# A change to a kernel

A Trainium2 kernel in raw Bass. Each change is traced through the code before it is run; then its result is given, and at the end why.

## The inputs

From the reference program:

~~~python
D_MODEL = 1024
BATCH = 1
SEQ = 256
DEPTH = 2
N_A = DEPTH // 2
N_B = DEPTH - N_A
D_FF = 2816
LRU_WIDTH = D_MODEL
LRU_BLOCKS = 4
LRU_BW = LRU_WIDTH // LRU_BLOCKS
CONV_W = 4
LRU_C = 8.0
N_HEADS = 16
HEAD_DIM = 64
D_ATTN = N_HEADS * HEAD_DIM
Q_BLOCK = 128
EPS = 1e-6
GRID_W = 64
CTX_LEN = 256
FOUR_GROUPS = 4
FOUR_GC = D_MODEL // 8
FOUR_WIDTH = FOUR_GROUPS * FOUR_GC
NA_HEADS = 8
NA_HEAD_DIM = D_MODEL // 16
NA_WIDTH = NA_HEADS * NA_HEAD_DIM
NA_WIN_ROWS = 8
NA_WIN_COLS = 16
POOL_SIZES = (2, 4, 8, 16)
POOL_GC = D_MODEL // len(POOL_SIZES)
MLP_HIDDEN = 4 * D_MODEL
N_MOD = 6
RMS_EPS = 1e-6
N_EVEN = (DEPTH + 1) // 2
N_ODD = DEPTH // 2
_drawn_inputs = setup_inputs
def setup_inputs(seed=0):
    out = dict(first_inputs(seed))
    for name, value in second_inputs(seed + 1).items():
        if name != "x":
            out[name + "_2"] = value
    return out
def setup_inputs(seed=0):
    import zlib
    import numpy as np
    out = dict(_drawn_inputs(seed))
    spreads = {}
    factors = {'ffn1_norm': 8.0,
     'mix_norm': 4.568,
     'a_b_r': 8.0,
     'a_b_i': 8.0,
     'kv_norm': 5.112,
     'k_norm': 8.0,
     'q_norm': 8.0,
     'ffn2_norm': 8.0,
     'norm1_g_2': 7.466,
     'norm2_g_2': 14.7,
     'q_norm_g_2': 24.853,
     'k_norm_g_2': 8.0,
     'rpb_2': 64.0,
     'pool_scale_2': 28.168}
    for name, (base, spread) in spreads.items():
        noise = np.random.default_rng([zlib.crc32(name.encode()), seed]).standard_normal(out[name].shape)
        drawn = base * np.exp(spread * noise) if base else spread * noise
        out[name] = __import__('jax').numpy.asarray(drawn.astype(out[name].dtype))
    for name, factor in factors.items():
        out[name] = (out[name] * factor).astype(out[name].dtype)
    return out
~~~

## The kernel

This version passes the check below. Parts that the changes do not touch are left out, as marked.

~~~python
from contextlib import ExitStack
import numpy as np
from concourse import bass, mybir
F32 = mybir.dt.float32
F32R = mybir.dt.float32r
ALU = mybir.AluOpType
ACT = mybir.ActivationFunctionType
AX_X = mybir.AxisListType.X
P = 128
D = 1024
T = 256
NC = D // P
# ... lines 13 to 17 left out
HD = 64
EPS = 1e-6
NMOD = 6
BIG = -1e30
UNIT = 1024
RING = 8
# ... lines 24 to 26 left out
GROUPS = [(0, 0), (0, 1), (0, 4), (0, 5), (0, 2), (0, 3), (0, 6), (0, 7), (0, 8), (0, 9), (0, 10), (0, 11)]
GROUPS += [(1, _n) for _n in range(12)]
HOME = {"ffn0": range(0, 4), "ffn1": range(4, 8), "ffn2": range(8, 13), "ffn3": range(13, 18), "mlp0": range(18, 22),
        "mlp1": range(22, 24)}
CTX_GROUPS = [[0, 1], [4, 5]]
MODS_AT = {"ffn0": [0] * 6 + [1] * 16, "ffn1": [0] * 6 + [1] * 16, "ffn2": [0] * 4 + [1, 1, 2, 1, 2, 1] + [1] * 12,
# ... lines 33 to 46 left out
PHASES = [("ffn0", 0), ("rec", 8), ("gates", 12), ("wout", 8), ("ffn1", 0),
# ... lines 48 to 55 left out
assert UNITS % RING == 0
# ... lines 57 to 76 left out
assert WHOLE[0] % 2 == 0 and DVE_HI - RING not in MOD_UNIT
# ... lines 78 to 80 left out
SMALL = ["ffn1_0", "ffn1_1", "mix_0", "mix_1", "kv", "ffn2_0", "ffn2_1", "n1_0", "n1_1", "n2_0", "n2_1",
# ... lines 82 to 87 left out
NSMALL = COL["kg"] + 4
CC = {"ident": 0, "ones": 128, "tri": 256, "stick": 384, "colmask": 768}
NCONST = CC["colmask"] + HD
# ... lines 91 to 93 left out
TY = {n: NC * i for i, n in enumerate(["cond", "cond2", "negabs", "e", "den", "q", "q2", "poly", "sp4", "nsp4", "relu",
                                       "G1", "Gc", "G2", "H1", "H2", "Gp", "s", "na", "na_rest", "tok", "tok_scale", "s_third", "s_one", "brh", "bih", "kcol", "kh", "kh1", "kh2", "kh3",
                                       "ky", "ky1", "ky2", "ky3"])}
OPS = {n: i for i, n in enumerate("ffn0 mix0 y ffn1 kv ffn2 mix1 att ffn3 even mixed mlp0 pool mlp1".split())}
ACC = {n: i for i, n in enumerate("ffn0 rec gate wout ffn1 k v ffn2 q wo ffn3 k2 fq2 v2 woe mlp0 pool mlp1".split())}
RD = {n: i for i, n in enumerate("ffn0 rec gate wout ffn1 k v ffn2 wo ffn3 k2 fq2 v2 woe mlp0 pool mlp1".split())}
NORMS = "start ffn0 wout ffn1 ctx ffn2 wo ffn3 woe pool".split()
NRM = {n: i for i, n in enumerate(NORMS)}
NORM_BANK = {n: 0 for n in ("start", "wout", "ctx", "wo", "ffn3", "woe", "pool")}
PE_SUMS = ["ffn3"]
POOL_SUMS = {"ctx": 0}
DVE_SUMS = {n: i for i, n in enumerate(n for n in NORMS if n not in PE_SUMS and n not in POOL_SUMS)}
ROOTS = {n: i for i, n in enumerate(n for n in NORMS if n != "ffn2")}
TS = T + 2
FRONT = {n: i for i, n in enumerate(["wout", "ffn2", "woe", "pool"])}
KCOL = 300
POOL_REACH = [1, 2, 4, 8]
CTX_FROM = 10
ATT_PUMP = [AT["wo"] + 4, AT["wo"] + 6] + [AT["ffn3"] + _g for _g in range(6)]
ATT_LO = [AT["wo"] + _n for _n in (2, 2, 3, 5, 7, 9, 11, 13)]
SUM_HALVES = 3
PLAIN = 4
WIDE = 7
TOKENS = MLS - 2
UP_BANK = [4, 5, 7, 6] + [4 + 2 * (_j % 2) for _j in range(PLAIN, FFS)]
NA_PUMP = [AT["woe"] + _n for _n in (3, 3, 4, 5, 6, 7, 8, 9)]
GATE_UNITS = [AT["gates"] + _n for _n in (0, 1, 2, 4, 8, 9, 10, 11)]
R_UNITS = [AT["gates"] + _n for _n in (3, 6)]
I_UNITS = [AT["gates"] + _n for _n in (5, 7)]
FFN_AT = {f"ffn{_n}": _n for _n in range(4)}
TURN_ORDER = (0, 2, 1, 3)
TURN_AT = {"ffn0": 0, "ffn1": 1, "ffn2": 2, "ffn3": 3, "mlp0": 4, "mlp1": 5}
FF_TOKENS = FFS - 3
STEPS = {"ffn0": 0, "ffn1": FFS, "ffn2": 2 * FFS, "ffn3": 3 * FFS, "mlp0": 4 * FFS, "mlp1": 4 * FFS + MLS}
class Signals:
    def __init__(self, sem):
        self.params_in = sem("params_in")
# ... lines 131 to 136 stand in the diff
        self.poolmat_in = sem("poolmat_in")
        self.out_done = sem("out_done")
        self.hi_ready = sem("hi_ready")
        self.first_unit_in = sem("first_unit_in")
        self.lo_ready = sem("lo_ready")
        self.unit_used = sem("unit_used")
        self.operand_hi = sem("operand_hi")
        self.operand_ready = sem("operand_ready")
        self.acc_ready = sem("acc_ready")
        self.acc_read = sem("acc_read")
        self.sq_ready = sem("sq_ready")
        self.pool_sum = sem("pool_sum")
        self.ctx_ssq = sem("ctx_ssq")
        self.ssq_ready = sem("ssq_ready")
        self.ms_psum = sem("ms_psum")
        self.ms_ready = sem("ms_ready")
        self.root_ready = sem("root_ready")
        self.up_ready = sem("up_ready")
        self.up_scaled = sem("up_scaled")
        self.up_copied = sem("up_copied")
        self.both_full = sem("both_full")
        self.both_hi = sem("both_hi")
        self.both_lo = sem("both_lo")
        self.tok_sums = sem("tok_sums")
        self.front_updated = sem("front_updated")
        self.zeros_set = sem("zeros_set")
        self.sums_copied = sem("sums_copied")
        self.up_added = sem("up_added")
        self.gated = sem("gated")
        self.relu_done = sem("relu_done")
        self.shift_hi = sem("shift_hi")
        self.shift_lo = sem("shift_lo")
        self.hid_f32 = sem("hid_f32")
        self.first_down = sem("first_down")
        self.hid_hi_ready = sem("hid_hi_ready")
        self.hid_ready = sem("hid_ready")
        self.cond_silu = sem("cond_silu")
# ... lines 174 to 180 left out
        self.lam_abs = sem("lam_abs")
        self.lam_exp = sem("lam_exp")
# ... lines 183 to 275 left out
def build(nc, stream, x_in, ctx_in, small, consts, late, poolmat, tab, out):
    with ExitStack() as es:
        def sb(name, cols, dt=F32):
            return es.enter_context(nc.sbuf_tensor(name, [P, cols], dt))
        raw = sb("raw", RING * UNIT)
        w_hi = sb("w_hi", RING * UNIT, F32R)
        w_lo = sb("w_lo", RING * UNIT, F32R)
        x_t = sb("x", NC * T)
# ... lines 284 to 288 left out
        prm = sb("prm", NSMALL)
        cst = sb("cst", NCONST)
# ... lines 291 to 297 left out
        x = x_t[:, :].rearrange("p (k t) -> p k t", k=NC)
# ... lines 299 to 306 left out
        tok_home = {"ffn0": buf[2][:, :].rearrange("p (k t) -> p k t", k=4), "ffn1": buf[2][:, :].rearrange("p (k t) -> p k t", k=4), "ffn2": buf[3][:, :].rearrange("p (k t) -> p k t", k=4), "ffn3": buf[2][:, :].rearrange("p (k t) -> p k t", k=4),
# ... lines 308 to 318 left out
        whole = [buf5[:, 0:UNIT], buf5[:, UNIT:2 * UNIT]]
# ... lines 320 to 330 left out
        sp_slots = [buf5[:, 0:n_att], buf5[:, n_att:2 * n_att], nrm[:, 0:n_att]]
        q_tok = [[buf[0][:, 1024:1536], buf[0][:, 1536:2048]], [buf5[:, 1536:2048], buf[3][:, 1536:2048]]]
        eps_ms = buf[4][:, 1536:1792]
        na_slots = [buf5[:, 0:512], buf5[:, 512:1024], nrm[:, 0:512], nrm[:, 512:1024]]
        sp_hi, sp_lo = hid_hi_t[:, 0:n_att], hid_lo_t[:, 0:n_att]
        sp_hif = hid_hi_t[:, 0:n_att].bitcast(F32)
        sum_mats = hid_hi_t[:, n_att:n_att + 2 * P]
        ones_r, tri_r = sum_mats[:, 0:P], sum_mats[:, P:2 * P]
        ident, ones, tri = (cst[:, CC[n]:CC[n] + P] for n in ("ident", "ones", "tri"))
        stick = cst[:, CC["stick"]:CC["stick"] + STICK]
        colmask = cst[:, CC["colmask"]:CC["colmask"] + HD]
        def ck(t, k=NC):
            return t[:, :].rearrange("p (k t) -> p k t", k=k)
        def col(name, k=0, n=1):
            return prm[:, COL[name] + k:COL[name] + k + n]
        def ty(name, k=0, n=1):
            return tiny[:, TY[name] + k:TY[name] + k + n]
        def part(l, n, k=None, c=0):
            if k is None:
                return mod[:, l, NC * n:NC * (n + 1), c]
            return mod[:, l, NC * n + k, c:c + 1]
        def u_lo(k, t0=0, t1=None):
            t1 = t0 + T if t1 is None else t1
            at = 0 if t0 < T else 2 * T
            return u_all[:, k, at + t0:at + t1]
        def half(b):
            return slice(b * 512, (b + 1) * 512)
        def bank2(b):
            return psum[:, b, :].rearrange("p (k t) -> p k t", k=2)
        def over2(row):
# ... lines 361 to 366 stand in the diff
        block = es.enter_context(nc.Block())
# ... lines 368 to 384 stand in the diff
                    load(slot, stream[i * (RING // 2) + slot])
            sp.wait_ge(S.out_done, 5 * 16)
        @block.gpsimd
        def _(pool):
            gp = nc.gpsimd
            def sum_squares(n):
                m = POOL_SUMS[NORMS[n]]
                for b in range(1, 4):
                    pool.wait_ge(S.sq_ready, 4 * n + b + 1)
                    if b > 1:
                        pool.wait_ge(S.pool_sum, 3 * m + b - 1)
                    a = buf[4][:, half(0)]
                    gp.tensor_tensor(a, a, buf[4][:, half(b)], ALU.add).then_inc(S.pool_sum, 1)
                pool.wait_ge(S.pool_sum, 3 * m + 3)
                gp.tensor_tensor(buf[4][:, 0:T], buf[4][:, 0:T], buf[4][:, T:2 * T], ALU.add).then_inc(S.ctx_ssq, 1)
            def group_sum(acc, done, count, dst, landed, landings):
                gp.partition_all_reduce(mod_row[:, :], acc, P, bass.bass_isa.ReduceOp.add).then_inc(done, 1)
                pool.wait_ge(done, count)
                pool.dma_start(dst, mod_row[0:1, :].rearrange("o (p m) -> o p m", m=4)).then_inc(landed, 16)
                pool.wait_ge(landed, 16 * landings)
            def softplus_lo(g):
                if g > SUM_HALVES:
                    pool.wait_ge(S.cum_ready, g)
                pool.wait_ge(S.sp_hi, g - SUM_HALVES + 1)
                gp.tensor_tensor(sp_lo, sp_slots[g % 3], sp_hif, ALU.subtract).then_inc(S.sp_lo, 1)
            def last_unit(g):
                return max(c for c, (group, _) in MOD_UNIT.items() if group == g)
            def sum_groups(name):
                for g in HOME[name]:
                    l, at = GROUPS[g][0], 4 * GROUPS[g][1]
                    pool.wait_ge(S.lo_ready, last_unit(g) + 1)
                    group_sum(mod_acc[MOD_ACC[g]], S.mod_summed, g + 1, mod[:, l, at:at + 4, 0], S.mod_in, g + 1)
                    for f in range(2):
                        if g == CTX_GROUPS[f][-1]:
                            for n in range(2):
                                at = 4 * GROUPS[CTX_GROUPS[f][n]][1]
                                group_sum(ctx_acc[n], S.ctx_summed, 2 * f + n + 1, mod[:, 0, at:at + 4, 1], S.ctx_mod_in, 2 * f + n + 1)
            pool.wait_ge(S.hi_ready, 4)
            pool.dma_start(cst[:, CC["tri"]:], consts[:, CC["tri"]:]).then_inc(S.mixer_consts_in, 16)
            for n, name in enumerate(NORMS):
                if name == "ffn0":
                    sum_groups("ffn0")
                    pool.wait_ge(S.conv_tap, 2 * (CONV - 1) * 4)
                    pool.dma_start(buf5[:, 0:2 * UNIT], stream[WHOLE[0] // 2]).then_inc(S.whole_in, 16)
                if name == "ctx":
                    pool.wait_ge(S.acc_ready, 4 * ACC["wout"] + 4)
                    pool.dma_start(buf[3][:, :], ctx_in).then_inc(S.ctx_in, 16)
                    sum_groups("ffn1")
                if name == "woe":
                    sum_groups("ffn2")
                    for g in range(SUM_HALVES, NC):
                        softplus_lo(g)
                    sum_groups("ffn3")
                    pool.wait_ge(S.acc_ready, 4 * ACC["ffn3"] + 4)
                    pool.dma_start(buf5[:, 0:NLATE], late).then_inc(S.late_in, 16)
                    pool.dma_start(buf[2][:, 0:TABW], tab[0]).then_inc(tab_in[0], 16)
                    pool.wait_ge(S.mixed_lo, 4)
                    pool.dma_start(buf[4][:, 0:TABW], tab[1]).then_inc(tab_in[1], 16)
                if name == "pool":
                    pool.wait_ge(S.na_max, 16)
                    pool.dma_start(buf[2][:, :], poolmat).then_inc(S.poolmat_in, 16)
                    sum_groups("mlp0")
                if name in POOL_SUMS:
                    sum_squares(n)
            sum_groups("mlp1")
        @block.scalar
        def _(act):
            sc = nc.scalar
            nxt = [0]
            def split_hi(c):
                if c in MOD_UNIT or c in WHOLE or c == DVE_HI:
                    return
                slot = c % RING
# ... lines 458 to 464 stand in the diff
                u = slice(slot * UNIT, (slot + 1) * UNIT)
                sc.activation(w_hi[:, u], raw[:, u], ACT.Copy).then_inc(S.hi_ready, 1)
            def pump_to(last):
                while nxt[0] <= min(last, UNITS - 1):
                    split_hi(nxt[0])
                    nxt[0] += 1
            def pump_one(last):
                if nxt[0] <= min(last, UNITS - 1):
                    split_hi(nxt[0])
# ... lines 474 to 481 stand in the diff
                if k == 0 and name in FRONT:
                    act.wait_ge(S.front_updated, FRONT[name] + 1)
                else:
                    x_updated(name, k // 2)
            def square(n, src, b):
                if b == 0 and n:
                    act.wait_ge(S.ms_psum, n)
                sc.activation(buf[4][:, half(b)], src[:, half(b)], ACT.Square).then_inc(S.sq_ready, 1)
            def root(name):
                act.wait_ge(S.ms_ready, NRM[name] + 1)
                sc.activation(root_t[:, 0:T], ms[:, 0:T], ACT.Sqrt).then_inc(S.root_ready, 1)
            def gain_operand(gain, name, norm=True, early=0, t0=0):
                for b in range(4):
                    for k in (2 * b, 2 * b + 1):
                        column_updated(name, k)
                        sc.activation(u_hi[:, k, t0:t0 + T], x[:, k, :], ACT.Identity, scale=col(gain, k))\
                          .then_inc(S.operand_hi, 1)
                    if norm:
                        square(NRM[name], x_t, b)
                pump_to(early - 1)
                if norm and name in ROOTS:
                    root(name)
            def norm_only(name, early=0):
                for b in range(4):
                    x_updated(name, b)
                    square(NRM[name], x_t, b)
                pump_to(early - 1)
                root(name)
            def normed_operand(n, shift):
                for k in range(NC):
# ... lines 512 to 518 left out
            def swiglu(name):
# ... lines 520 to 533 left out
                for j in range(FFS - 2):
                    hidden(j, unit_at(name, "down", j) if j >= 2 else 0)
                    pump_to(c0 + RING + j if j < 2 else unit_at(name, "down", j))
# ... lines 537 to 553 left out
            def mlp_operand(name, gain, b):
                mlp_hi(name, gain, b)
                square(NRM[name], x_t, b)
            def sqrelu(name):
# ... lines 558 to 560 left out
                def pumped(j):
                    return min(unit_at(name, "up", j + 1) + 1 + RING + int(MODS_AT[name][j + 1] > 0), last - 1 - 2 * (j == MLS - 2)) if j + 1 < MLS else last - 1
# ... lines 563 to 579 left out
                    act.wait_ge(S.both_full, NC * m + k + 1)
                    sc.activation(m_both[:, k, 0:T], ck(buf[3])[:, k, :], ACT.Identity, bias=part(m, 3, k)).then_inc(S.both_hi, 1)
                relu(0)
                relu(1)
                hi(0)
                pump_to(c0 + RING - 1)
                relu(2)
                hi(1)
                pump_to(c0 + 9)
                hi(2)
                pump_to(pumped(2))
                for j in range(3, MLS):
                    (relu if j < WIDE else copy_sums)(j)
                    if j < MLS - 2:
                        pump_one(pumped(j))
                    hi(j)
                    if j == MLS - 2:
                        for i in range(4):
                            copy_tokens(name, i)
                    pump_to(pumped(j))
                    if j < 5:
                        for k in range(4 * j - 12, 4 * j - 8):
                            both_hi(k)
                    if name == "mlp0" and j == 8:
                        sc.activation(ps_hi, part(1, 0).unsqueeze(2).broadcast_to([P, NC, 2]), ACT.Copy)\
                          .then_inc(S.pool_shift_hi, 1)
            def first_hi(b):
                x_updated("start", b)
                for k in (2 * b, 2 * b + 1):
                    sc.activation(u_hi[:, k, 0:T], x[:, k, :], ACT.Identity, scale=col("ffn1_0", k))\
# ... lines 610 to 622 stand in the diff
            swiglu("ffn0")
            gain_operand("mix_0", "ffn0", early=AT["rec"] + AHEAD)
            pump_to(AT["gates"] + 6)
            xc = ck(buf[0])
            act.wait_ge(S.mod_summed, HOME["ffn0"][-1] + 1)
            act.wait_ge(S.ctx_summed, 2)
            for b in range(4):
                act.wait_ge(S.acc_read, 4 * RD["rec"] + b + 1)
                for k in (2 * b, 2 * b + 1):
                    sc.activation(xc[:, k, :], pad[:, k, 0:T], ACT.Identity, bias=col("cb", k), scale=col("cw0", k))\
                      .then_inc(S.conv_first, 1)
            r, ig, tn = ck(buf[2]), ck(buf[3]), ck(buf[4])
            def xc_hi(b):
                act.wait_ge(S.conv_tap, 2 * (CONV - 1) * (b + 1))
                sc.activation(u_hi[:, 2 * b:2 * b + 2, T:2 * T], xc[:, 2 * b:2 * b + 2, :], ACT.Copy)\
                  .then_inc(S.xc_hi, 1)
            def r_gate(n):
                if n == 0:
                    act.wait_ge(S.lam_ready, 4)
                act.wait_ge(S.r_ready, n + 1)
                for k in (2 * n, 2 * n + 1):
                    sc.activation(r[:, k, :], bank2(n)[:, k % 2, :], ACT.Tanh, bias=ty("brh", k), scale=0.5).then_inc(S.r_read, 1)
            def i_gate(n):
                act.wait_ge(S.i_ready, n + 1)
                for k in (2 * n, 2 * n + 1):
                    sc.activation(ig[:, k, :], bank2(n)[:, k % 2, :], ACT.Tanh, bias=ty("bih", k), scale=0.5).then_inc(S.i_read, 1)
            def r_tanh(n):
                if n == 0:
                    act.wait_ge(S.ms_psum, NRM["ffn0"] + 1)
                act.wait_ge(S.r_read, 2 * n + 2)
                for k in (2 * n, 2 * n + 1):
                    sc.activation(tn[:, k, :], r[:, k, :], ACT.Tanh, bias=ty("sp4", k), scale=ty("sp4", k)).then_inc(S.lru_tanh, 1)
            def decay(n):
                act.wait_ge(S.lru_tanh, 2 * n + 2)
                for k in (2 * n, 2 * n + 1):
                    sc.activation(r[:, k, :], r[:, k, :], ACT.Exp, bias=ty("nsp4", k), scale=ty("nsp4", k)).then_inc(S.lru_decay, 1)
# ... lines 659 to 740 left out
            def q_roots(h):
# ... lines 742 to 745 left out
                sc.activation(root, root, ACT.Exp, scale=0.5).then_inc(S.q_root, 1)
# ... lines 747 to 762 left out
            def decay_rest(g):
                d = sp_slots[g % 3]
                act.wait_ge(S.z_abs, g + 1)
                sc.activation(d, d, ACT.Exp, scale=-1.0).then_inc(S.e_ready, 1)
# ... lines 767 to 779 left out
            def weights(g):
                act.wait_ge(S.w_arg, g + 1)
                z = z_slots[g % 4]
                sc.activation(z, z, ACT.Exp).then_inc(S.w_ready, 1)
# ... lines 784 to 868 left out
            def na_exp(i):
                act.wait_ge(S.na_max, i + 1)
                e, a = na_slots[i % 4], 4 * (i % 4)
                sc.activation(e, e, ACT.Exp, bias=ty("na", a + 1), scale=-1.0, accum_out=ty("na", a + 2)).then_inc(S.na_e, 1)
# ... lines 873 to 910 left out
            for b in range(4):
# ... lines 912 to 914 left out
                sc.activation(buf[4][:, half(b)], x_t[:, half(b)], ACT.Square).then_inc(S.tok_sq, 1)
# ... lines 916 to 923 left out
            mlp_hi("pool", "H2", 0)
            for b in range(4):
                if b < 3:
                    mlp_hi("pool", "H2", b + 1)
                square(NRM["pool"], x_t, b)
            pump_to(AT["mlp1"] + AHEAD + 1)
            root("pool")
            sqrelu("mlp1")
            for b in range(3):
                act.wait_ge(S.acc_read, 4 * RD["mlp1"] + 2 * b + 2)
                act.dma_start(out[:, half(b)], x_t[:, half(b)]).then_inc(S.out_done, 16)
            for k in (NC - 2, NC - 1):
                act.wait_ge(S.acc_read, 4 * RD["mlp1"] + k + 1)
                act.dma_start(out[:, k * T:(k + 1) * T], x_t[:, k * T:(k + 1) * T]).then_inc(S.out_done, 16)
        def sum_of(name, n):
            if name == "mlp1" and n in (0, 7):
                return bank2(4 if n == 0 else 5)[:, 0, :]
            return bank2(n // 2)[:, n % 2, :]
        @block.vector
        def _(dve):
            ve = nc.vector
            nxt = [0]
            chain = [0]
            def link(ins):
                chain[0] += 1
                ins.then_inc(S.dve_chain, 1)
                dve.wait_ge(S.dve_chain, chain[0])
            def split_lo(c):
                if c in MOD_UNIT:
                    modulate(c, *MOD_UNIT[c])
# ... lines 954 to 965 stand in the diff
                dve.wait_ge(S.hi_ready, SPLIT[c] - (c >= DVE_HI))
                ve.tensor_tensor(w_lo[:, u], raw[:, u], w_hi[:, u].bitcast(F32), ALU.subtract).then_inc(S.lo_ready, 1)
            macs = [0]
            def accumulate(acc, w, k, which):
                c = ty("cond", 2 * k + which)
                if k == 0:
                    return ve.tensor_scalar(acc, w, c, None, ALU.mult)
                return ve.scalar_tensor_tensor(acc, w, c, acc, ALU.mult, ALU.add)
            def mac_done(ins):
# ... lines 975 to 981 stand in the diff
                    dve.wait_ge(S.mod_summed, MOD_FREE[g])
                f = 0 if g in CTX_GROUPS[0] else 1
                ctx = g in CTX_GROUPS[f]
                if ctx and q == 0 and f == 1:
                    dve.wait_ge(S.ctx_summed, 2)
                n = CTX_GROUPS[f].index(g) if ctx else None
                acc = mod_acc[MOD_ACC[g]]
                w = [raw[:, (c % RING) * UNIT + kk * 512:(c % RING) * UNIT + (kk + 1) * 512] for kk in range(2)]
                if q:
                    dve.wait_ge(S.lo_ready, c - MOD_BACK[c] + 1)
                mac_done(accumulate(acc, w[0], 2 * q, 0))
                first = macs[0]
                if ctx:
                    mac_done(accumulate(ctx_acc[n], w[0], 2 * q, 1))
                dve.wait_ge(S.mod_mac, first)
                ins = accumulate(acc, w[1], 2 * q + 1, 0)
                if ctx:
                    mac_done(ins)
                    dve.wait_ge(S.mod_mac, first + 1)
                    ins = accumulate(ctx_acc[n], w[1], 2 * q + 1, 1)
                ins.then_inc(S.lo_ready, 1)
            def pump_to(last):
                while nxt[0] <= min(last, UNITS - 1):
                    split_lo(nxt[0])
                    nxt[0] += 1
            def pump_one(last):
                if nxt[0] <= min(last, UNITS - 1):
                    split_lo(nxt[0])
                    nxt[0] += 1
            def acc_ready(name, b):
# ... lines 1012 to 1031 left out
            def update_x(name, coef=None, banks=range(4)):
                for b in banks:
# ... lines 1034 to 1038 left out
                    if coef is None or isinstance(coef, float):
                        ins = ve.scalar_tensor_tensor(x_t[:, half(b)], psum[:, b, :], coef or 1.0, x_t[:, half(b)],
# ... lines 1041 to 1046 left out
            def gain_operand_lo(op, gain, first=0, end=NC):
                for k in range(first, end):
                    dve.wait_ge(S.operand_hi, NC * OPS[op] + k + 1)
                    ve.scalar_tensor_tensor(u_lo(k), x[:, k, :], col(gain, k), u_hif[:, k, 0:T],
                                            ALU.mult, ALU.subtract).then_inc(S.operand_ready, 1)
# ... lines 1052 to 1058 left out
            def update_and_operand(name, op, gain, coef, t0=0):
# ... lines 1060 to 1063 left out
                for b in range(5):
# ... lines 1065 to 1068 left out
                    elif b < 4:
                        acc_ready(name, b)
                        ve.scalar_tensor_tensor(x_t[:, half(b)], psum[:, b, :], coef, x_t[:, half(b)],
# ... lines 1072 to 1077 left out
            def update_first(name, op, gain, coef, t0=0):
                def update(b):
                    acc_ready(name, b)
                    ve.scalar_tensor_tensor(x_t[:, half(b)], psum[:, b, :], coef, x_t[:, half(b)], ALU.mult, ALU.add)\
# ... lines 1082 to 1117 left out
            def decay_rates():
                dve.wait_ge(S.lam_exp, 1)
# ... lines 1120 to 1131 left out
            def swiglu(name):
# ... lines 1133 to 1151 left out
                for j in range(FFS - 2):
                    hidden(j, unit_at(name, "down", j) - 1 if j >= 3 else 0)
                    pump_to(c0 + RING + j if j < 2 else unit_at(name, "down", j) - 1)
                    if name == "ffn2" and CTX_FROM <= j <= CTX_FROM + NC:
                        context_operand(j - CTX_FROM)
                    if name == "ffn0" and j == 4:
# ... lines 1158 to 1171 left out
            def add_bias(l, at, end, c=0):
                link(ve.tensor_tensor(mod[:, l, at:end, c], mod[:, l, at:end, c],
                                      prm[:, COL["bmod"] + 48 * l + at:COL["bmod"] + 48 * l + end], ALU.add))
# ... lines 1175 to 1178 left out
            def sqrelu(name):
# ... lines 1180 to 1183 left out
                def pumped(j):
                    return min(unit_at(name, "up", j + 1) + 1 + RING, last - 1 - 2 * (j == MLS - 2)) if j + 1 < MLS else last - 1
# ... lines 1186 to 1221 left out
                pump_to(c0 + RING - 1)
                squared(1)
                low(1)
                pump_to(c0 + RING)
                pump_to(c0 + 9)
                squared(2)
                pump_to(c0 + 2 + RING)
                low(2)
                pump_to(pumped(2))
                for j in range(3, MLS):
                    if j < WIDE:
                        scaled(j, t2, "s", 4 + 2 * (j % 2))
                    else:
                        added(j)
                    if 3 < j < MLS - 2:
                        pump_one(pumped(j))
                    squared(j)
                    if 3 < j < MLS - 2:
                        pump_one(pumped(j))
                    low(j)
                    if 3 < j < 6:
                        for k in range(4 * j - 16, 4 * j - 12):
                            both_lo(k)
                    if j < 5:
                        for k in range(4 * j - 12, 4 * j - 8):
                            both_full(k)
                    if m and j == MLS - 1:
                        modulation_in(HOME["mlp1"][-1])
                        add_bias(1, 40, 48)
                    pump_to(pumped(j))
                    if name == "mlp0" and j == 9:
# ... lines 1253 to 1258 stand in the diff
            link(ve.tensor_tensor(ty("negabs", n=NC), ty("relu", n=NC), ty("q", n=NC), ALU.add))
# ... lines 1260 to 1268 stand in the diff
            rms("start")
            swiglu("ffn0")
            update_first("ffn0", "mix0", "mix_0", 0.5)
            link(ve.memset(pad[:, :, 0:CONV - 1], 0.0))
            pump_to(AT["rec"] + AHEAD - 1)
            rms("ffn0")
            pump_to(AT["rec"] + 7 + 3)
            pump_to(AT["gates"] + 6)
            for b in range(4):
                acc_ready("rec", b)
                ve.tensor_tensor(pad[:, 2 * b:2 * b + 2, CONV - 1:], bank2(b), over2(rstd[:, :]), ALU.mult)\
                  .then_inc(S.acc_read, 1)
            xc = ck(buf[0])
            def xc_lo(b):
                dve.wait_ge(S.xc_hi, b + 1)
                ve.tensor_tensor(u_lo(slice(2 * b, 2 * b + 2), T), xc[:, 2 * b:2 * b + 2, :],
                                 u_hif[:, 2 * b:2 * b + 2, T:2 * T], ALU.subtract).then_inc(S.xc_lo, 1)
            for b in range(4):
                base = 2 * (CONV - 1) * b
                for tap in range(1, CONV):
                    for kk in range(2):
                        if tap == 1:
                            dve.wait_ge(S.conv_first, 2 * b + kk + 1)
                        else:
                            dve.wait_ge(S.conv_tap, base + 2 * (tap - 2) + kk + 1)
                        k = 2 * b + kk
                        ve.scalar_tensor_tensor(xc[:, k, :], pad[:, k, tap:tap + T], col(f"cw{tap}", k), xc[:, k, :],
                                                ALU.mult, ALU.add).then_inc(S.conv_tap, 1)
                if b:
# ... lines 1298 to 1324 left out
            def y_lo(b):
                dve.wait_ge(S.operand_hi, NC * OPS["y"] + 2 * b + 2)
                ve.tensor_tensor(u_lo(slice(2 * b, 2 * b + 2)), ck(buf[1])[:, 2 * b:2 * b + 2, :],
# ... lines 1328 to 1373 left out
            gain_operand_lo("ffn2", "ffn1_1")
# ... lines 1375 to 1478 left out
            ve.tensor_copy(sum_mats, cst[:, CC["ones"]:CC["ones"] + 2 * P]).then_inc(S.sum_mats, 1)
# ... lines 1480 to 1564 left out
            def na_scores(i):
# ... lines 1566 to 1571 left out
                at = (h % 4) * 6 * HD + (2 - 2 * qt) * HD
                t = tabs[h // 4][:, at:at + T]
                bias = bass.AP(t.tensor, t.offset, [t.ap[0], [TABW - at, 2], [1, T]])
# ... lines 1575 to 1606 left out
            for b in range(5):
# ... lines 1608 to 1611 left out
                elif b == 1:
# ... lines 1613 to 1680 left out
        def _(pe):
            te = nc.tensor
            def unit_ready(c, i=0):
                pe.wait_ge(S.lo_ready, RING * i + c + 1)
# ... lines 1685 to 1688 left out
            def norm_sum(name):
# ... lines 1690 to 1701 left out
                if n == 0:
                    pe.wait_ge(S.consts_in, 16)
# ... lines 1704 to 1707 left out
            def product(dst, c, at, hi, lo, first, last, begins=None):
                w = slice((c % RING) * UNIT + at, (c % RING) * UNIT + at + P)
# ... lines 1710 to 1723 left out
            def second_unit(c, dst):
                at = (c % RING) * UNIT
                pe.wait_ge(S.hi_ready, SPLIT[c])
                for k in range(NC):
                    w = slice(at + k * P, at + (k + 1) * P)
# ... lines 1729 to 1734 left out
                for k in range(NC):
                    ins = te.matmul(dst, w_lo[:, at + k * P:at + (k + 1) * P], u_hi[:, k, 0:T], start=False, stop=k == NC - 1,
# ... lines 1737 to 1783 left out
            def wide_hi(c, i, bank, both=u_both):
                at = (c % RING) * UNIT
                pe.wait_ge(S.hi_ready, (RING - 2) * i + SPLIT[c] - (c >= DVE_HI))
                for k in range(NC):
                    ins = te.matmul(bank2(bank), w_hi[:, at + k * P:at + (k + 1) * P], both[:, k, :], start=k == 0, stop=False,
# ... lines 1789 to 1792 left out
            def wide_lo(c, i, bank, at_half=1, hi=u_hi):
                at = (c % RING) * UNIT
                unit_ready(c, i)
                for k in range(NC):
                    ins = te.matmul(bank2(bank)[:, at_half, :], w_lo[:, at + k * P:at + (k + 1) * P], hi[:, k, 0:T], start=False,
# ... lines 1798 to 1813 left out
            def token_products(b, c, hi, lo, first, last, begins):
                w = slice((c % RING) * UNIT + (b % 2) * 512, (c % RING) * UNIT + (b % 2 + 1) * 512)
                t = slice((b // 2) * P, (b // 2 + 1) * P)
# ... lines 1817 to 1830 left out
            def swiglu(name, norm, free=lambda: None):
                c0, h0, a0 = AT[name], STEPS[name], FFN_AT[name] * (FFS - PLAIN)
                def down(j, slot, c, i=0, last=False):
                    pe.wait_ge(S.hid_ready, h0 + j + 1)
                    one_k(c, i, ff_hi[:, slot, :], ff_lo[:, slot, :], 0, False, last)
                def down_tokens(j, slot, c, i=0, first=False, last=False):
                    pe.wait_ge(S.hid_ready, h0 + j + 1)
                    unit_ready(c, i)
                    for b in TURN_ORDER:
                        ins = token_products(b, c, ff_hi[:, slot, :], ff_lo[:, slot, :], first, last, b == 0)
# ... lines 1841 to 1844 left out
                if name == "ffn0":
# ... lines 1846 to 1945 left out
            pe.wait_ge(S.x_front_in, 16)
            busy(4)
            swiglu("ffn0", "start")
            project("rec", "mix0", 0, lambda b: read("ffn0", b), hooks={2: lambda: norm_sum("ffn0")})
            pe.wait_ge(S.ms_ready, NRM["ffn0"] + 1)
# ... lines 1951 to 1996 left out
            def token_product(dst, c, at, k, tt, first, last, t0=0):
                w, t = slice((c % RING) * UNIT + at, (c % RING) * UNIT + at + 512), slice(t0 + tt * P, t0 + (tt + 1) * P)
# ... lines 1999 to 2080 left out
            def sums_after(g):
# ... lines 2082 to 2085 left out
                te.matmul(bank2(4), tri, s[:, :, 0:T], start=True, stop=False, skip_group_check=True)
# ... lines 2087 to 2089 left out
                te.matmul(psum[:, 5, 0:T].rearrange("p (h c) -> p h c", h=2), tri, s[:, :, T:STICK], start=True, stop=True,
# ... lines 2091 to 2106 left out
            def attend(g):
                pe.wait_ge(S.w_ready, g + 1)
                for part_, (v0, at, end) in enumerate(((0, 0, T), (D, T, STICK))):
                    for h in range(2):
                        p0, f = HD * h, (2 * g + h) * HD
                        w = z_slots[g % 4][:, h * STICK + at:h * STICK + end]
# ... lines 2113 to 2151 left out
            for tt in range(2):
                for k in range(NC):
                    at = ((AT["k2"] + k // 2) % RING) * UNIT + (k % 2) * 512
                    w, t, dst = slice(at, at + 512), slice(T + tt * P, T + (tt + 1) * P), psum[:, 4 + tt, :]
# ... lines 2156 to 2167 left out
            def turn_keys2():
                read("k2", 3)
                for m in range(4):
                    for j in range(4):
                        at = (j + 2) % 4 * P
                        ins = te.transpose(psum[:, 4 + m, at:at + P], buf[4][:, j * 512 + m * P:j * 512 + (m + 1) * P], ident)
                    ins.then_inc(S.k2_turned, 1)
            def turn_queries2():
                pe.wait_ge(S.q2_scaled, 2)
                pe.wait_ge(S.dft1_out, 4)
                for b in range(2):
                    for m in range(4):
                        chunk, tt = 2 * b + m // 2, m % 2
                        at = 1024 + tt * 512 + chunk * P
                        ins = te.transpose(psum[:, 4 + b, m * P:(m + 1) * P], buf[0][:, at:at + P], ident)
                    ins.then_inc(S.q2_turned, 1)
            dftc = buf5[:, 1024:1024 + 2 * P]
            def token_dft(g):
# ... lines 2186 to 2191 left out
                for qt in range(2):
                    at = qt * 512
                    ins = te.matmul(psum[:, 4 + g % 2, :], buf[4][:, at + g * P:at + (g + 1) * P],
                                    buf5[:, at:at + 512], start=qt == 0, stop=qt == 1)
# ... lines 2196 to 2330 left out
            def pool_block(dst, g, at, hi, lo, first):
                c = AT["pool"] + g // 2
                w = slice((c % RING) * UNIT + ((g % 2) * 4 + at * 2) * P, (c % RING) * UNIT + ((g % 2) * 4 + at * 2 + 2) * P)
                ins = te.matmul(dst, hi, w_hi[:, w], start=first, stop=False, skip_group_check=True)
                te.matmul(dst, lo, w_hi[:, w], start=False, stop=False, skip_group_check=True)
                return ins, te.matmul(dst, hi, w_lo[:, w], start=False, stop=at == 1, skip_group_check=True)
            def pool_channels(g, halves=(0, 1)):
                if g % 2 == 0:
                    unit_ready(AT["pool"] + g // 2)
                for kk in halves:
                    k = 2 * g + kk
                    operand("pool", k)
                    for qt in range(2):
                        t = slice(qt * P, (qt + 1) * P)
# ... lines 2345 to 2390 left out
def weight_stream(w):
    units = np.zeros((UNITS, P, UNIT), np.float32)
# ... lines 2393 to 2396 left out
    def blocks(m):
        return m.reshape(2, 2, 2, P, 2, P).transpose(0, 3, 1, 2, 4, 5).reshape(2, P, UNIT)
    def halves(m):
        return m.reshape(4, 2, P, 512).transpose(0, 2, 1, 3).reshape(4, P, UNIT)
    mods = w["w_mod_2"].reshape(2, 4, 2, P, 12, 4, P).transpose(0, 4, 1, 3, 2, 6, 5).reshape(-1, P, UNIT)
# ... lines 2402 to 2434 left out
    return units.reshape(UNITS // 2, 2, P, UNIT).transpose(0, 2, 1, 3).reshape(UNITS // 2, P, 2 * UNIT)
def by_feature(v):
    return v.reshape(NC, P).T
def small_params(w):
    prm = np.zeros((P, NSMALL), np.float32)
# ... lines 2440 to 2443 left out
    for n, v in enumerate(vectors):
        prm[:, NC * n:NC * (n + 1)] = by_feature(v)
    prm[:, COL["cond"]:COL["cond"] + 2 * NC:2] = by_feature(w["c_2"][0])
    prm[:, COL["cond"] + 1:COL["cond"] + 2 * NC:2] = by_feature(w["c_ctx_2"])
    prm[:, COL["bmod"]:COL["bmod"] + 96] = w["b_mod_2"].reshape(96, P).T
    for name, v in (("kg", w["k_norm"]), ("qg", w["q_norm"][0]), ("kg2", w["k_norm_g_2"][0]),
                    ("qg2", w["q_norm_g_2"][0])):
        prm[:HD, COL[name]] = v
        prm[HD:, COL[name]] = v
    return prm
def shape_constants():
    p = np.arange(P)
    cst = np.zeros((P, NCONST), np.float32)
    cst[:, CC["ident"]:CC["ident"] + P] = np.eye(P)
    cst[:, CC["ones"]:CC["ones"] + P] = 1.0
    cst[:, CC["tri"]:CC["tri"] + P] = p[:, None] >= p[None, :]
    diagonal = np.where(p[:, None] < p[None, :], 0.0, BIG)
    cst[:, CC["stick"]:CC["stick"] + P] = diagonal
    cst[:, CC["stick"] + T:CC["stick"] + STICK] = diagonal
# ... lines 2463 to 2465 left out
    cst[:, CC["colmask"]:CC["colmask"] + HD] = np.tile(np.where(window, 0.0, BIG), (2, 1))
# ... lines 2467 to 2480 left out
    return cst, late, pools
def bias_windows(rpb):
# ... lines 2483 to 2485 left out
    for c in range(64):
        at = 64 + 15 - c
        rows = wide[:, :, at:at + 64]
# ... lines 2489 to 2491 left out
def kernel(**inputs):
# ... lines 2493 to 2497 left out
    cst, late, poolmat = shape_constants()
    arrays = {"stream": weight_stream(w), "x_in": tokens(w["x"][0]), "ctx_in": tokens(w["ctx_2"][0]),
              "small": small_params(w), "consts": cst, "late": late, "poolmat": poolmat, "tab": bias_windows(w["rpb_2"][0])}
# ... lines 2501 to 2509 left out
~~~

## The check

Each version is built for the chip and then run in the instruction-level simulator with its race detector on. The run must end, and the outputs must be finite and agree with the reference within bounds. A version can fail by a data race, a semaphore race, a deadlock, NaN or inf, wrong values, a read of memory that it has not written, or a refusal by the build. The simulator fills memory that was never written with NaN and refuses most reads of bytes that still belong to an earlier tile.

## Change 1, to the kernel above

~~~diff
--- before.py
+++ after.py
@@ -131,6 +131,8 @@
         self.consts_in = sem("consts_in")
         self.mixer_consts_in = sem("mixer_consts_in")
         self.x_front_in = sem("x_front_in")
+        self.first_gain_in = sem("first_gain_in")
+        self.x_second_in = sem("x_second_in")
         self.x_rest_in = sem("x_rest_in")
         self.ctx_in = sem("ctx_in")
         self.late_in = sem("late_in")
@@ -361,6 +363,8 @@
             return row.unsqueeze(1).broadcast_to([P, 2, T])
         def sem(name):
             return es.enter_context(nc.semaphore(name))
+        def landings(c):
+            return 16 * (c // RING + 1 + int(c % RING // 2 == 1 and c != 2))
         S = Signals(sem)
         raw_landed = [sem(f"raw_landed{n}") for n in range(RING // 2)]
         tab_in = [sem(f"tab_in{n}") for n in range(2)]
@@ -368,17 +372,20 @@
         @block.sync
         def _(sp):
             sp.dma_start(raw[:, 0:UNIT], stream[0][:, 0:UNIT]).then_inc(S.first_unit_in, 16)
-            sp.dma_start(prm[:, :], small).then_inc(S.params_in, 16)
-            sp.dma_start(x_t[:, 0:1024], x_in[:, 0:1024]).then_inc(S.x_front_in, 16)
+            sp.dma_start(prm[:, 0:NC], small[:, 0:NC]).then_inc(S.first_gain_in, 16)
+            sp.dma_start(x_t[:, 0:512], x_in[:, 0:512]).then_inc(S.x_front_in, 16)
+            sp.dma_start(x_t[:, 512:1024], x_in[:, 512:1024]).then_inc(S.x_second_in, 16)
             sp.dma_start(x_t[:, 1024:2048], x_in[:, 1024:2048]).then_inc(S.x_rest_in, 16)
-            sp.dma_start(raw[:, UNIT:2 * UNIT], stream[0][:, UNIT:2 * UNIT]).then_inc(raw_landed[0], 16)
+            for n in range(1, 4):
+                at = slice(n % 2 * UNIT, (n % 2 + 1) * UNIT)
+                sp.dma_start(raw[:, n * UNIT:(n + 1) * UNIT], stream[n // 2][:, at]).then_inc(raw_landed[n // 2], 16)
+            sp.dma_start(prm[:, NC:], small[:, NC:]).then_inc(S.params_in, 16)
+            sp.dma_start(cst[:, 0:CC["tri"]], consts[:, 0:CC["tri"]]).then_inc(S.consts_in, 16)
             def load(pair, src, i=0):
                 slot = pair % (RING // 2)
                 sp.dma_start(raw[:, 2 * slot * UNIT:2 * (slot + 1) * UNIT], src).then_inc(raw_landed[slot], 16)
-            for pair in range(1, RING // 2):
+            for pair in range(2, RING // 2):
                 load(pair, stream[pair])
-                if pair == 1:
-                    sp.dma_start(cst[:, 0:CC["tri"]], consts[:, 0:CC["tri"]]).then_inc(S.consts_in, 16)
             with sp.Fori(1, UNITS // RING) as i:
                 for slot in range(RING // 2):
                     sp.wait_ge(S.lo_ready, RING * i + 2 * slot + 2 - RING)
@@ -458,7 +465,7 @@
                 if c == 0:
                     act.wait_ge(S.first_unit_in, 16)
                 else:
-                    act.wait_ge(raw_landed[slot // 2], 16 * (c // RING + 1))
+                    act.wait_ge(raw_landed[slot // 2], landings(c))
                 before = [n for n in range(c - RING, -1, -RING) if n not in MOD_UNIT and n not in WHOLE]
                 if before:
                     act.wait_ge(S.unit_used, SPLIT[before[0]] + 1)
@@ -474,8 +481,8 @@
                     nxt[0] += 1
             def x_updated(name, b):
                 if name == "start":
-                    act.wait_ge(S.x_front_in if b < 2 else S.x_rest_in, 16)
-                    act.wait_ge(S.params_in, 16)
+                    act.wait_ge(S.x_rest_in if b > 1 else S.x_second_in if b else S.x_front_in, 16)
+                    act.wait_ge(S.first_gain_in, 16)
                 else:
                     act.wait_ge(S.acc_read, 4 * RD[name] + b + 1)
             def column_updated(name, k):
@@ -610,13 +617,13 @@
                       .then_inc(S.operand_hi, 1)
             sc.preload_act_table_set("exp_and_others")
             pump_to(0)
-            act.wait_ge(S.lam_abs, 1)
-            sc.activation(ty("e", n=NC), ty("negabs", n=NC), ACT.Exp).then_inc(S.lam_exp, 1)
             for b in range(4):
                 first_hi(b)
             pump_to(3)
             for b in range(4):
                 square(0, x_t, b)
+            act.wait_ge(S.lam_abs, 1)
+            sc.activation(ty("e", n=NC), ty("negabs", n=NC), ACT.Exp).then_inc(S.lam_exp, 1)
             pump_to(7)
             root("start")
             sc.activation(ty("cond", n=16), col("cond", n=16), ACT.Silu).then_inc(S.cond_silu, 1)
@@ -954,12 +961,12 @@
                     return
                 u = slice((c % RING) * UNIT, (c % RING + 1) * UNIT)
                 if c in WHOLE:
-                    dve.wait_ge(raw_landed[c % RING // 2], 16 * (c // RING + 1))
+                    dve.wait_ge(raw_landed[c % RING // 2], landings(c))
                     dve.wait_ge(S.lo_ready, c)
                     dve.sem_inc(S.lo_ready, 1)
                     return
                 if c == DVE_HI:
-                    dve.wait_ge(raw_landed[c % RING // 2], 16 * (c // RING + 1))
+                    dve.wait_ge(raw_landed[c % RING // 2], landings(c))
                     dve.wait_ge(S.unit_used, SPLIT[c - RING] + 1)
                     ve.tensor_copy(w_hi[:, u], raw[:, u]).then_inc(S.hi_by_dve, 1)
                     dve.wait_ge(S.hi_by_dve, 1)
@@ -975,7 +982,7 @@
                 macs[0] += 1
                 ins.then_inc(S.mod_mac, 1)
             def modulate(c, g, q):
-                dve.wait_ge(raw_landed[(c % RING) // 2], 16 * (c // RING + 1))
+                dve.wait_ge(raw_landed[(c % RING) // 2], landings(c))
                 if g == 0 and q == 0:
                     dve.wait_ge(S.cond_silu, 1)
                 if q == 0 and MOD_FREE[g]:
@@ -1253,6 +1260,9 @@
                         dve.wait_ge(S.pool_shift_hi, 1)
                         ve.tensor_tensor(ps_lo, part(1, 0).unsqueeze(2).broadcast_to([P, NC, 2]), ps_hif, ALU.subtract).then_inc(S.pool_shift_lo, 1)
             ve.memset(zeros.bitcast(F32), 0.0).then_inc(S.zeros_set, 1)
+            pump_to(0)
+            gain_operand_lo("ffn0", "ffn1_0")
+            pump_to(3)
             dve.wait_ge(S.params_in, 16)
             link(ve.tensor_scalar(ty("relu", n=NC), col("lam", n=NC), -1.0, 0.0, ALU.mult, ALU.max))
             link(ve.tensor_scalar(ty("q", n=NC), col("lam", n=NC), 0.0, None, ALU.max))
@@ -1260,9 +1270,6 @@
             ve.tensor_scalar(ty("negabs", n=NC), ty("negabs", n=NC), -1.0, None, ALU.mult).then_inc(S.lam_abs, 1)
             ve.tensor_scalar(ty("brh", n=NC), col("br", n=NC), 0.5, None, ALU.mult).then_inc(S.lam_ready, 1)
             ve.tensor_scalar(ty("bih", n=NC), col("bi", n=NC), 0.5, None, ALU.mult).then_inc(S.lam_ready, 1)
-            pump_to(0)
-            gain_operand_lo("ffn0", "ffn1_0")
-            pump_to(3)
             for b in range(4):
                 add_squares("start", b)
             pump_to(7)
~~~

### Trace

1. Hunks in order.
- `Signals`: adds `first_gain_in` and `x_second_in`.
- `build`: adds `landings(c) = 16 * (c // RING + 1 + int(c % RING // 2 == 1 and c != 2))`.
- Sync queue: `prm` is loaded as columns 0:NC (`first_gain_in`) and NC: (`params_in`). `x_t` 0:1024 becomes 0:512 (`x_front_in`) and 512:1024 (`x_second_in`). Raw units 1, 2 and 3 are loaded singly on `raw_landed[0]`, `[1]`, `[1]`. `consts_in` moves earlier, and the pair loop starts at 2.
- Scalar `split_hi`: waits for `landings(c)`.
- Scalar `x_updated("start")`: three x semaphores, and `first_gain_in` in place of `params_in`.
- Scalar start: the wait on `lam_abs` and the Exp move behind the squares.
- Vector `split_lo` (WHOLE and DVE_HI branches) and `modulate`: wait for `landings(c)`.
- Vector start: `pump_to(0)`, `gain_operand_lo("ffn0", ...)` and `pump_to(3)` move in front of the `params_in` wait and the lam work.

2. Do the single raw loads put the right bytes in the right slots? With UNIT = 1024, n=1 gives `at` 1024:2048 of `stream[0]` into raw 1024:2048. For n=2, `at` is 0:1024 of `stream[1]` into raw 2048:3072. For n=3, `at` is 1024:2048 of `stream[1]` into raw 3072:4096. `weight_stream` packs two units side by side per row, so the halves are correct. Pairs 2 and 3 then fill raw 4096:8192. All eight slots are written once.

3. Do the totals agree with `landings`? In the first pass `raw_landed[0]` receives 16 (unit 1; unit 0 uses `first_unit_in`). `raw_landed[1]` receives 16 + 16 = 32, and `[2]` and `[3]` receive 16 each. Each `Fori` trip adds 16 to each.
- c=1: 16. c=2: 16. c=3: 16·(1+1) = 32. c=4..7: 16.
- c=8: 32 on `[0]`. c=10 and c=11: 16·(2+1) = 48, against 32 + 16 = 48.
- c=18: 64, against 32 + 32 = 64. The last pass, c = UNITS−6, asks 16·(UNITS/8 + 1), which is the final total.

No wait asks for more than arrives, so the numbers cause no hang.

4. Does each wait identify its own load? The loop's reload of slot 1 waits `lo_ready >= 8i + 4 - 8`, which is 4 for i=1. Unit 3's low half follows its high half, which follows the 32 wait. The third increment on `raw_landed[1]` is therefore ordered after the 32 wait, and later trips repeat that with one DMA in flight per semaphore. For c=3 the 32 is the sum of both DMAs, so it is met only when both have landed.

5. The remaining case is c=2. It waits `raw_landed[1] >= 16` while the two loads of n=2 and n=3 have been issued back to back on the sync queue:
`sp.dma_start(raw[:, n * UNIT:(n + 1) * UNIT], stream[n // 2][:, at]).then_inc(raw_landed[n // 2], 16)`.
No sync wait stands between the two issues. Could unit 3's increments meet unit 2's wait? Each is a 128-partition transfer spread over the 16 DMA engines, each engine adding 1 when its part lands. The Trainium skill's DMA page says engines finish independently, completion is not FIFO per issuing engine, and two DMAs in flight sharing a semaphore can let a wait pass with the first not fully landed. A concrete case: 15 engines finish unit 2 and one lags (15), then a faster engine finishes its part of unit 3 (16). The wait passes with one engine's share of raw 2048:3072 outstanding.

6. Does another line close this? `split_hi(2)` performs only that wait, then `sc.activation(w_hi[:, u], raw[:, u], ACT.Copy)`. The `before` list is empty for c=2. The earlier waits on the scalar queue concern unit 0, unit 1 (`raw_landed[0]`), the x loads and the gain; none covers unit 2. The 32 wait of c=3 comes after unit 2's Copy. The low half on the vector engine relies on `hi_ready` and inherits the same gap. So nothing printed orders unit 2's landing before its read, and the wait at 16 can be met by different increments.

7. Was this exposure there earlier? Formerly `load(1, stream[1])` was the only first-pass increment of `raw_landed[1]`, a single DMA of both units. The old 16 wait was its full count. The exposure is new.

8. Gain columns: does `first_hi` read only what `first_gain_in` covers? It reads `col("ffn1_0", k)`, k 0..7. `ffn1_0` is the first name in SMALL, and `small_params` writes vector n at NC·n, so columns 0:8 match, although the definition of `COL` is left out. `gain_operand_lo` reads the same columns behind `operand_hi` >= k+1, which follows the scalar engine's wait.

9. Other parameters: the scalar Silu reads `col("cond", n=16)` after the wait on `lam_abs`, which the vector engine increments after `params_in`. The vector lam work still waits `params_in`. Later scalar reads of `prm` follow that same point.

10. x loads: `first_hi(b)` reads columns 512b:512b+512. b=0 waits `x_front_in`, b=1 `x_second_in`, b=2 and 3 `x_rest_in`. The squares repeat after those waits on the same queue. `pe.wait_ge(S.x_front_in, 16)` precedes `busy(4)`, whose body is left out; whether it touches x columns 512:1024 cannot be decided here.

11. Could the reordered starts deadlock? Scalar: unit 0, eight operands, units 1 to 3, four squares, then `lam_abs`. Vector: zeros, low of unit 0 (hi_ready 1), eight low operands (operand_hi 1..8), units 1 to 3 (hi_ready up to 4), then `params_in` and the lam chain, which releases `lam_abs`. None of the scalar's steps before `lam_abs` awaits vector work: `square(0, ...)` skips its `ms_psum` wait for n=0. The order is acyclic. `decay_rates` still waits for `lam_exp`.

12. Weighing: slot addresses, totals, parameter coverage and start order hold. The fault is the c=2 wait at 16 on a semaphore that two unordered DMAs raise. It is present on the first pass whatever the schedule, as a missing order. A stale read of raw unit 2 is its possible consequence, but the ambiguous wait itself is met first. The forecast is a semaphore race on `raw_landed[1]`.

Verdict before the run: it fails with a semaphore race (chance of passing: 13 in 100).

### Result

The version failed with a semaphore race.

~~~text
SemaphoreRace: Activation (I-311) waits for semaphore $249 raw_landed1 >= 16, which can be met by SP (I-58) (incremented it to 16) and also by SP (I-59) (incremented it to 32): on hardware the wait may pass after either.
~~~

## Trying a fix

Step 5 found it: `$249 raw_landed1 >= 16` is Activation's wait for c=2, and I-58 and I-59 are the loads of units 2 and 3. The clause `and c != 2` allows that count. Waiting for 32 needs both landings and no further semaphore.

~~~diff
--- before.py
+++ after.py
@@ -365,5 +365,5 @@
             return es.enter_context(nc.semaphore(name))
         def landings(c):
-            return 16 * (c // RING + 1 + int(c % RING // 2 == 1 and c != 2))
+            return 16 * (c // RING + 1 + int(c % RING // 2 == 1))
         S = Signals(sem)
         raw_landed = [sem(f"raw_landed{n}") for n in range(RING // 2)]
~~~

For c=2 the wait becomes 32, the sum of both single loads, so neither landing alone can meet it. The next increment of that semaphore belongs to the reload, which waits for `lo_ready` 4 and so follows this wait. Counts for other units stay unchanged, and no deadlock arises because neither load depends on unit 2's split. The remaining risk is the left-out body of `busy`, which may read x columns that `x_front_in` no longer covers. Chance of passing: 81 in 100.

The patched version passed the check.

The run confirms that a wait for 32 for unit 2 clears the race and that no second fault hid behind it; nothing was run on a chip. It cures the fault with more order than needed: unit 2's split now waits for unit 3 too, so its overlap with that landing is given up, while the other splits and the start order stay. The doubt about `busy` was a guess at left-out lines, and the check raised nothing there.

## Why change 1 failed

With two DMAs in flight on one semaphore, an increment that a wait does not count is safe only when it is ordered after that wait, or after the increments that the wait does count. Unit 3's increments were ordered after neither. Before the change the single pair load supplied the whole first-pass count, and the next increments came after the wait. By the Trainium skill's DMA page a chip could be harmed too: the Copy into `w_hi` could read part of raw 2048:3072 before it lands (not run).

The trace in hindsight. The forecast was right. Steps 5, 6 and 7 decided it, and they hold. Recounted: c=3 gives 32, c=10 and c=11 give 48, c=18 gives 64, all equal to the supply; in the patched version c=2 also gives 32. Step 1's "`consts_in` moves earlier" holds for the text only: on the sync queue that load still comes after units 2 and 3 and before pair 2; no later step rests on it. Step 8 rested partly on the left-out `COL`; step 10 left `busy(4)` open; step 11's `hi_ready` values rest on the left-out `SPLIT`. The patched version keeps the gain split, the x split and the new start order, so those doubts are settled for the check, not for the chip.

To carry over. When one DMA is split into several on the same semaphore, check every wait below the full sum: with both loads in flight, a partial count does not say which of them landed.
